# A change to a kernel

A Trainium2 kernel in raw Bass. Each change is traced through the code before it is run; then its result is given, and at the end why.

## The inputs

From the reference program:

~~~python
D_MODEL = 1024
BATCH = 1
SEQ = 256
DEPTH = 2
GRID_W = 64
CTX_LEN = 256
EPS = 1e-6
ROPE_BASE = 10000.0
N_MOD = 9
A_HEADS = 4
A_QK = 32
A_V = 2 * A_QK
A_QCOLS = A_HEADS * 2 * A_QK
A_COLS = 2 * A_QCOLS + A_HEADS * A_V
A_SCALE = A_QK ** -0.5
Q_BLOCK = 128
B_HEADS = 4
B_KV_HEADS = 2
B_DIM = 64
WINDOW = 128
BLOCK = 128
B_QCOLS = B_HEADS * B_DIM
B_KCOLS = B_KV_HEADS * B_DIM
B_COLS = B_QCOLS + 2 * B_KCOLS
B_SCALE = B_DIM ** -0.5
C_HEADS = 8
C_HEAD_DIM = 64
C_INNER = C_HEADS * C_HEAD_DIM
C_GROUPS = 2
C_STATE = 64
C_CONV = 5
CHUNK = 128
C_XBC = C_INNER + 2 * C_GROUPS * C_STATE
C_COLS = C_INNER + C_XBC + 2 * C_HEADS
IN_COLS = A_COLS + B_COLS + C_COLS
MIX_WIDTH = A_HEADS * A_V + B_HEADS * B_DIM + C_INNER
D_FF = 2816
kernel_name = 'hybrid_dit_diffattn_swa_ssd_macaron'
~~~

The reference program's inputs, by name, type and shape:

~~~text
x: float32 [1, 256, 1024]
c: float32 [1, 1024]
ctx: float32 [1, 256, 1024]
c_ctx: float32 [1024]
w_mod: float32 [2, 1024, 9216]
b_mod: float32 [2, 9216]
norm_ffn1: float32 [2, 1024]
ffn1_w13: float32 [2, 1024, 5632]
ffn1_w2: float32 [2, 2816, 1024]
norm_mix: float32 [2, 1024]
w_in: float32 [2, 1024, 2576]
w_out: float32 [2, 1024, 1024]
qn_a: float32 [2, 32]
kn_a: float32 [2, 32]
lam_q1: float32 [2, 32]
lam_k1: float32 [2, 32]
lam_q2: float32 [2, 32]
lam_k2: float32 [2, 32]
subln_a: float32 [2, 64]
qn_b: float32 [2, 64]
kn_b: float32 [2, 64]
sink_b: float32 [2, 4]
conv_w: float32 [2, 5, 768]
conv_b: float32 [2, 768]
dt_bias: float32 [2, 2, 8]
a_log: float32 [2, 2, 8]
d_skip: float32 [2, 8]
gnorm_c: float32 [2, 512]
norm_ffn2: float32 [2, 1024]
ffn2_w13: float32 [2, 1024, 5632]
ffn2_w2: float32 [2, 2816, 1024]
~~~

## The kernel

This version passes the check below. Parts that the changes do not touch are left out, as marked.

~~~python
import math
from contextlib import ExitStack
import numpy as np
import concourse.bass as bass
from concourse import mybir
F32 = mybir.dt.float32
F32R = mybir.dt.float32r
ALU = mybir.AluOpType
ACT = mybir.ActivationFunctionType
AX_X = mybir.AxisListType.X
LN_EXP_SET = 6
P = 128
DEPTH = 2
D_MODEL = 1024
KT = D_MODEL // P
LAT = 256
CTX = 256
T = LAT + CTX
TT = T // P
EPS = 1e-6
D_FF = 2816
PAIRS = D_FF // 256
# ... lines 23 to 33 left out
GRID_W = 64
DROP = -(2.0 ** 100)
DT_MIN = 1.0e-37
MOD_TILES = 72
# ... lines 38 to 47 stand in the diff
def constants():
    k, masks = np.zeros((P, N_CONST), np.float32), np.zeros((P, N_MASKS), np.float32)
    masks[:, M_ID:M_ID + P] = np.eye(P)
    i = np.arange(P)
    k[:, K_ID:K_ID + P] = np.eye(P)
    k[:, K_MEAN:K_MEAN + P] = 1.0 / D_MODEL
    k[:, K_BLK32:K_BLK32 + P] = (i[:, None] // 32 == i[None, :] // 32) / 32.0
    k[:, K_BLK64:K_BLK64 + P] = (i[:, None] // 64 == i[None, :] // 64) / 64.0
    k[:, K_C256:K_C256 + P] = 1.0 / 256
    t = np.arange(LAT)
    row, col = (t // GRID_W).astype(np.float32), (t % GRID_W).astype(np.float32)
    for dim, perm, cos, sin in ((32, K_PERMA, K_COSA, K_SINA), (64, K_PERMB, K_COSB, K_SINB)):
        q = dim // 4
        for m in range(P):
            if m % (2 * q) < q:
                k[m + q, perm + m] = -1.0
            else:
                k[m - q, perm + m] = 1.0
        inv = (np.float32(10000.0) ** (-np.arange(q, dtype=np.float32) / np.float32(q))).astype(np.float32)
        ar, ac = row[:, None] * inv, col[:, None] * inv
        ang = np.concatenate([ar, ar, ac, ac], axis=-1).T.astype(np.float32)
        k[:, cos:cos + LAT] = np.cos(ang)[i % dim]
        k[:, sin:sin + LAT] = np.sin(ang)[i % dim]
    for qt in range(2):
        far = np.abs(t[None, :] - (qt * P + i)[:, None]) > 128
        masks[:, M_WIN + qt * LAT:M_WIN + (qt + 1) * LAT] = np.where(far, DROP, 0.0)
    masks[:, M_TRI:M_TRI + P] = np.where(i[None, :] >= i[:, None], 0.0, DROP)
    masks[:, M_TRI + P:M_TRI + 2 * P] = np.where(i[None, :] <= i[:, None], 0.0, DROP)
    k[:, K_ONES:K_ONES + P] = 1.0
    k[:, K_EPS] = EPS
    k[:, K_SIGN] = np.where(i < 8, 1.0, -1.0)
# ... lines 79 to 85 stand in the diff
        def sb(scope, name, shape, dt=F32):
            return scope.enter_context(nc.sbuf_tensor(name, [P] + shape, dt))
        spill = nc.dram_tensor("x_spill", [P, KT * T], F32, kind="Internal").ap()
        tot_dram = nc.dram_tensor("decay_totals", [DEPTH, 16, TT], F32, kind="Internal").ap()
        ps = ctx.enter_context(nc.psum_tensor("ps", [P, 8, 512], F32))
        const = sb(ctx, "const", [N_CONST])
        cols = sb(ctx, "cols", [DEPTH, N_COLS])
        mod_t = sb(ctx, "mod_t", [2, DEPTH * MOD_TILES])
        mod_acc = sb(ctx, "mod_acc", [2, 4])
# ... lines 95 to 100 stand in the diff
        h_lo = sb(ctx, "h_lo", [KT, T], F32R)
        w_hi = sb(ctx, "w_hi", [3, UNIT], F32R)
        w_lo = sb(ctx, "w_lo", [3, UNIT], F32R)
        raw = sb(ctx, "raw", [2, UNIT])
        with ExitStack() as ffn:
            x_res = sb(ffn, "x_res", [KT, T])
            raw2 = sb(ffn, "raw2", [UNIT])
            cb = sb(ffn, "cb", [2, D_MODEL])
            a_hi = sb(ffn, "a_hi", [2, T], F32R)
            a_lo = sb(ffn, "a_lo", [2, T], F32R)
            sg = sb(ffn, "sg", [2, T])
            gu = sb(ffn, "gu", [2, T])
            mod_raw = sb(ffn, "mod_raw", [2, 2, D_MODEL])
            mod_prod = sb(ffn, "mod_prod", [2, D_MODEL])
# ... lines 115 to 120 stand in the diff
        cv = sb(mix, "cv", [6, T])
        qk = sb(mix, "qk", [7, T])
        vtok = sb(mix, "vtok", [TT, 384])
        with ExitStack() as s:
# ... lines 125 to 151 left out
        const_in_s, cols_in_s, x_in_s, cb_in_s = sem("const_in_s"), sem("cols_in_s"), sem("x_in_s"), sem("cb_in_s")
        raw_in = [sem(f"raw_in{i}") for i in range(3)]
        mix_in = [sem(f"mix_in{i}") for i in range(2)]
        sel_done, masks_in_s, masks_done = sem("sel_done"), sem("masks_in_s"), sem("masks_done")
# ... lines 156 to 161 stand in the diff
        sq_done, acc_done, mean_done, rstd_done, t_done, aff_done, h_hi_s, h_lo_s = (
            sem(n) for n in ("sq_done", "acc_done", "mean_done", "rstd_done", "t_done", "aff_done", "h_hi_s", "h_lo_s"))
        spilled, x_back, wo_evac, out_s = sem("spilled"), sem("x_back"), sem("wo_evac"), sem("out_s")
        pj_evac, pads, conv_step, cv_ready = sem("pj_evac"), sem("pads"), sem("conv_step"), sem("cv_ready")
        xt_mm, xt_evac, c_two_in = sem("xt_mm"), sem("xt_evac"), sem("c_two_in")
        row_act, row_dve, tot_out, etb_in = sem("row_act"), sem("row_dve"), sem("tot_out"), sem("etb_in")
        qmean, qrst, qk1, rv_mm, rv_evac, qcos, qsin = (
            sem(n) for n in ("qmean", "qrst", "qk1", "rv_mm", "rv_evac", "qcos", "qsin"))
        nwt_s = sem("nwt_s")
        xd_done, st_mm, st_step, st_done, st_zero = sem("xd_done"), sem("st_mm"), sem("st_step"), sem("st_done"), sem("st_zero")
        x_mm, ex_done, mt_done, ce_mm, cexp_done, hd_mm, y_step, z_silu, y_done = (
            sem(n) for n in ("x_mm", "ex_done", "mt_done", "ce_mm", "cexp_done", "hd_mm", "y_step", "z_silu", "y_done"))
        sc_mm, mx_done, nmx_done, exp_done, rc_step, a_done, tr_mm, at_evac, pv_mm, ot_evac = (
            sem(n) for n in ("sc_mm", "mx_done", "nmx_done", "exp_done", "rc_step", "a_done", "tr_mm", "at_evac", "pv_mm", "ot_evac"))
        fsq_done, fmean, frst, f_norm, mix_hi_s, mix_lo_s = (
            sem(n) for n in ("fsq_done", "fmean", "frst", "f_norm", "mix_hi_s", "mix_lo_s"))
        lam_s, lam_e, o_mm = sem("lam_s"), sem("lam_e"), sem("o_mm")
        tile_done, raw_copied, rows_zero = sem("tile_done"), sem("raw_copied"), sem("rows_zero")
# ... lines 180 to 190 left out
        def streams(nt):
            return range(nt // LAT)
        def c_(off, n=1):
            return const[:, off:off + n]
        def col(layer, off, n=1, p0=0, p1=P):
# ... lines 196 to 205 stand in the diff
        NT = len(TILES)
        def unit_of(g):
            return (g + 1) // 2 if g > 1 else 0
        def second_of_unit(g):
# ... lines 210 to 267 left out
        def score_bank(layer, e):
            return 2 + 2 * (e % 2) if e < first_b(layer) else 4 + e % 2
        def keys_of(qt):
            return (0, T) if qt < 2 else (LAT, CTX)
# ... lines 272 to 278 stand in the diff
        PARTS = NT // 2
        def mix_loads(layer, m):
            return layer * len(range(m % 2, MIX_UNITS, 2)) + m // 2 + 1
        def raw_of(slot):
            return raw2[:, :] if slot == 2 else raw[:, slot, :]
        block = ctx.enter_context(nc.Block())
        @block.sync
        def _(sp):
            def load(f, u_src, slot, turn):
                sp.wait_ge(lo_ready, 3 * turn + slot - 2)
                sp.dma_start(raw_of(slot), u_src).then_inc(raw_in[slot], 16)
            def load_ffn(f):
                base = ffn_base(f) // 3
# ... lines 292 to 297 stand in the diff
                    sp.dma_start(raw_of(1), ffn_in[f, 1]).then_inc(raw_in[1], 16)
                with sp.Fori(1, PAIRS) as i:
                    load(f, ffn_in[f, 3 * i - 1], 2, base + i - 1)
                    load(f, ffn_in[f, 3 * i], 0, base + i)
                    load(f, ffn_in[f, 3 * i + 1], 1, base + i)
                load(f, ffn_in[f, FFN_UNITS - 1], 2, base + PAIRS - 1)
            def load_mix(layer):
                base = mix_base(layer)
                for m in range(MIX_UNITS):
                    sp.wait_ge(lo_ready, base - 2 if m == 0 else base - 1 if m == 1 else base + m - 1)
                    if m == 3:
                        sp.wait_ge(t_done, 8 * (3 * layer + 2))
                        sp.dma_start(spill, x_res[:, :, :].rearrange("p k t -> p (k t)")).then_inc(spilled, 16)
                    if m < DT_UNIT:
                        sp.dma_start(raw[:, m % 2, :], proj_in[layer, m]).then_inc(mix_in[m % 2], 16)
                    elif m == DT_UNIT:
                        sp.dma_start(raw[:, m % 2, 0:P], dt_in[layer]).then_inc(mix_in[m % 2], 16)
                    elif m < PROJ_UNITS:
                        sp.dma_start(raw[:, m % 2, :], proj_in[layer, m - 1]).then_inc(mix_in[m % 2], 16)
                    else:
                        sp.dma_start(raw[:, m % 2, :], out_w_in[layer, m - PROJ_UNITS]).then_inc(mix_in[m % 2], 16)
                    if m == PROJ_UNITS + 1:
                        sp.wait_ge(hd_mm, 4 * (layer + 1))
                        sp.wait_ge(spilled, 16 * (layer + 1))
                        sp.dma_start(x_res[:, :, :].rearrange("p k t -> p (k t)"), spill).then_inc(x_back, 16)
# ... lines 323 to 334 stand in the diff
                load_ffn(2 * layer + 1)
            for d in range(KT):
                sp.wait_ge(y_evac, updated(3, PAIRS - 1, d))
                sp.dma_start(out[:, d, :], x_res[:, d, 0:LAT]).then_inc(out_s, 16)
            sp.wait_ge(out_s, 16 * KT)
        @block.gpsimd
        def _(pool):
            def load_piece(q):
                for half in range(2):
# ... lines 344 to 349 stand in the diff
                        with pool.Fori(lo, hi) as i:
                            load_piece(i + (q0 - lo))
                if f in LAST_PIECE:
                    load_piece(LAST_PIECE[f])
            def mixer_rows(layer):
# ... lines 355 to 358 left out
                pool.wait_ge(h_lo_s, 8 * (3 * layer + 2))
# ... lines 360 to 367 left out
                        pool.dma_start(c_two[64 * d:64 * d + 64, g, 0:nt], cv[64 * g:64 * g + 64, 5, 0:nt]).then_inc(c_two_in, 16)
                pool.wait_ge(tot_out, 16 * (layer + 1))
                for d in range(2):
# ... lines 371 to 378 stand in the diff
                        pool.wait_ge(mix_lo_s, 8)
                    for q in range(MOD_PRE[f][0], sum(MOD_PRE[f])):
                        load_piece(q)
# ... lines 382 to 385 left out
        def _(act):
# ... lines 387 to 390 left out
            def split(slot, f, i):
                act.wait_ge(raw_in[slot], 16 * (f * PAIRS + i) + 16)
                if not (f == 0 and isinstance(i, int) and i == 0):
                    act.wait_ge(unit_done, ffn_base(f) + 3 * i + slot - 2)
                act.activation(w_hi[:, slot, :], raw_of(slot), ACT.Copy).then_inc(hi_ready, 1)
            def split_mix(layer, m):
                n = P if m == DT_UNIT else UNIT
                act.wait_ge(mix_in[m % 2], 16 * mix_loads(layer, m))
                act.wait_ge(unit_done, mix_base(layer) + m - 2)
                act.activation(w_hi[:, m % 3, 0:n], raw[:, m % 2, 0:n], ACT.Copy).then_inc(hi_ready, 1)
# ... lines 401 to 405 left out
            def norm_square(n, d, nt, x_ready):
                act.wait_ge(*x_ready)
                if d == 0:
                    if n:
                        act.wait_ge(mean_done, n)
                    dst = n_acc[:, 0:nt]
                else:
                    if d < 3:
# ... lines 414 to 430 stand in the diff
                        act.activation(seg, seg, ACT.Identity, scale=abg[:, n, 0, s, d:d + 1],
# ... lines 432 to 437 stand in the diff
                        act.wait_ge(mul_done, 2 * (f * PAIRS + i) - 1 + m)
                    act.activation(sg[:, m, 0:nt], ps[:, m, 0:nt], ACT.Silu).then_inc(silu_done, 1)
            def round_product(f, i, nt):
                for m in range(2):
                    act.wait_ge(mul_done, 2 * (f * PAIRS + i) + m + 1)
                    act.activation(a_hi[:, m, 0:nt], gu[:, m, 0:nt], ACT.Copy).then_inc(act_hi_s, 1)
            def ffn_phase(f):
                nt, base = ffn_tokens(f), ffn_base(f)
                act.wait_ge(unit_done, base + 1)
                silu_gate(f, 0, nt)
                split(0, f, 1)
                act.wait_ge(unit_done, base + 2)
# ... lines 450 to 456 left out
                def turn(i, last=False):
                    act.wait_ge(unit_done, base + 3 * i)
                    silu_gate(f, i, nt)
                    split(2, f, i)
                    act.wait_ge(unit_done, base + 3 * i + 1)
# ... lines 462 to 465 left out
                    act.wait_ge(unit_done, base + 3 * i + 2)
# ... lines 467 to 528 left out
            def evacuate(layer, g):
                what, j = TILES[g]
# ... lines 531 to 614 left out
            def decay_rows(layer, part):
# ... lines 616 to 638 left out
                else:
                    act.wait_ge(row_act, ra + 8)
                    act.activation(x_rows[0:16, :], r[0], ACT.Copy).then_inc(row_act, 1)
            def attention(layer, what, e):
                nt, b = out_tokens(layer), att_base(layer)
                if what == "ot":
                    last = [i for i, (kind, h, qt) in enumerate(att_items(layer)) if (0 if kind == "A" else 2) + h // 2 == e][-1]
                    act.wait_ge(pv_mm, (b + last + 1) // 2)
                    act.activation(ao[:, e, 0:nt], ps[:, 7, 0:nt], ACT.Copy).then_inc(ot_evac, 1)
# ... lines 648 to 662 left out
                    x.then_inc(exp_done, 1)
                else:
                    act.wait_ge(tr_mm, b + e + 1)
                    if e >= 4:
# ... lines 667 to 683 stand in the diff
                ffn_phase(2 * layer + 1)
        @block.vector
        def _(dve):
            stt, tt, ts = dve.scalar_tensor_tensor, dve.tensor_tensor, dve.tensor_scalar
            def split(slot, f, i):
                dve.wait_ge(hi_ready, ffn_base(f) + 3 * i + slot + 1)
                tt(w_lo[:, slot, :], raw_of(slot), w_hi[:, slot, :], ALU.subtract).then_inc(lo_ready, 1)
            def split_mix(layer, m):
                n = P if m == DT_UNIT else UNIT
                dve.wait_ge(hi_ready, mix_base(layer) + m + 1)
                tt(w_lo[:, m % 3, 0:n], raw[:, m % 2, 0:n], w_hi[:, m % 3, 0:n], ALU.subtract).then_inc(lo_ready, 1)
# ... lines 695 to 699 left out
            def mod_tile(q, j, first=False):
                if j == 0:
                    if not first:
                        dve.wait_ge(mod_put, q)
                if j % 2 == 0:
                    dve.wait_ge(mod_in_s[j // 2], 16 * q + 16)
                for s in range(2):
                    if not (first and j == 0):
                        dve.wait_ge(mod_step, 8 * q + 2 * j + s - 1)
                    dve.tensor_tensor_reduce(mod_prod[:, s], mod_raw[:, j // 2, j % 2], cb[:, s, :], 1.0, 0.0, ALU.mult,
# ... lines 710 to 716 stand in the diff
                        mod_tile(q, j, first=(q == 0))
            derived = [0]
            def chained(ins):
                derived[0] += 1
                ins.then_inc(derive_s, 1)
# ... lines 722 to 728 stand in the diff
                    return mod_t[:, :, t0:t0 + KT], b.unsqueeze(1).to_broadcast([P, 2, KT])
                if what == "ab":
                    m, b = chunk(0)
                    chained(tt(abg[:, n, 1], m, b, ALU.add))
                    m, b = chunk(1)
                    chained(tt(abg[:, n, 0], m, b, ALU.add))
                    w = cols[:, layer, C_NORM + k * KT:C_NORM + (k + 1) * KT].unsqueeze(1).to_broadcast([P, 2, KT])
                    chained(stt(out=abg[:, n, 0], in0=abg[:, n, 0], scalar=1.0, in1=w, op0=ALU.add, op1=ALU.mult))
                else:
                    m, b = chunk(2)
                    chained(tt(abg[:, n, 2], m, b, ALU.add))
                    if k != 1:
                        chained(ts(abg[:, n, 2], abg[:, n, 2], 0.5, None, ALU.mult))
            def add_square(n, d, nt):
                dve.wait_ge(sq_done, 8 * n + d + 1)
                if d >= 2:
                    dve.wait_ge(acc_done, 7 * n + d - 1)
                tt(n_acc[:, 0:nt], n_acc[:, 0:nt], n_t[:, d % 2, 0:nt], ALU.add).then_inc(acc_done, 1)
            def norm_rest(n, nt, late=()):
                def remainder(d):
                    dve.wait_ge(h_hi_s, 8 * n + d + 1)
                    tt(h_lo[:, d, 0:nt], n_t[:, d % 2, 0:nt], h_hi[:, d, 0:nt], ALU.subtract).then_inc(h_lo_s, 1)
                dve.wait_ge(acc_done, 7 * n + 7)
                dve.wait_ge(rstd_done, 2 * n + 2)
                for d in range(KT):
                    if d >= 2:
                        dve.wait_ge(h_lo_s, 8 * n + d - 1)
                    tt(n_t[:, d % 2, 0:nt], x_res[:, d, 0:nt], n_rstd[:, 0:nt], ALU.mult).then_inc(t_done, 1)
                    if d >= 1:
                        remainder(d - 1)
                    if d >= KT - len(late):
                        late[d - KT + len(late)]()
                remainder(KT - 1)
            def product(f, i, nt):
                for m in range(2):
                    dve.wait_ge(silu_done, 2 * (f * PAIRS + i) + m + 1)
                    if not (f == 0 and isinstance(i, int) and i == 0):
                        dve.wait_ge(act_lo_s, 2 * (f * PAIRS + i) - 1 + m)
                    tt(gu[:, m, 0:nt], ps[:, 2 + m, 0:nt], sg[:, m, 0:nt], ALU.mult).then_inc(mul_done, 1)
                for m in range(2):
                    dve.wait_ge(act_hi_s, 2 * (f * PAIRS + i) + m + 1)
                    tt(a_lo[:, m, 0:nt], gu[:, m, 0:nt], a_hi[:, m, 0:nt], ALU.subtract).then_inc(act_lo_s, 1)
# ... lines 771 to 776 left out
            def ffn_phase(f):
                nt, base = ffn_tokens(f), ffn_base(f)
                n = NORM_OF_FFN[f]
                def after_last(m):
                    if f % 2 == 0:
                        split_mix(f // 2, m)
                    elif f < 3:
# ... lines 784 to 790 stand in the diff
                split(0, f, 1)
                dve.wait_ge(unit_done, base + 2)
                product(f, 0, nt)
                split(1, f, 1)
# ... lines 795 to 797 left out
                def down(i, units, add_n=None, piece=None, gate_split=None):
                    for d in range(KT):
                        if d < KT - 1:
                            dve.wait_ge(down_done, (f * PAIRS + i) * (KT - 1) + d + 1)
                        else:
                            dve.wait_ge(unit_done, units)
# ... lines 804 to 976 left out
            def states(layer, what, k):
                def half(d, c):
# ... lines 979 to 1026 left out
            def attention(layer, what, e):
# ... lines 1028 to 1030 left out
                if what == "mx":
# ... lines 1032 to 1037 left out
                    else:
# ... lines 1039 to 1041 left out
                        tt(sm[:, 2:3], sm[:, 1:2], lam[:, 88 + h:89 + h], ALU.min).then_inc(nmx_done, 1)
# ... lines 1043 to 1048 left out
                if e == 0:
                    dve.wait_ge(lam_e, layer + 1)
                    stt(out=lam[:, 68:69], in0=lam[:, 67:68], scalar=-lam_init(layer), in1=lam[:, 66:67],
                        op0=ALU.add, op1=ALU.subtract).then_inc(lam_s, 1)
                    dve.wait_ge(lam_s, LAM_STEPS * (layer + 1))
                dve.wait_ge(exp_done, b + e + 1)
                if kind == "A":
# ... lines 1056 to 1058 left out
                    stt(out=p0, in0=p1, scalar=sm[:, 8:9], in1=p0, op0=ALU.mult, op1=ALU.add).then_inc(a_done, 1)
                else:
                    step(tt(sm[:, 6:7], sm[:, 4:5], sm[:, 5:6], ALU.add))
                    step(dve.reciprocal(sm[:, 7:8], sm[:, 6:7]))
                    ts(p0, p0, sm[:, 7:8], None, ALU.mult).then_inc(a_done, 1)
            def group_norm(layer, what, k):
# ... lines 1065 to 1067 left out
                for i, dst, src in MIXED[k]:
                    x = (zs if k < 2 else ao)[:, src, 0:nt]
                    if what == "no":
                        gain = col(layer, C_GNORM + src) if k < 2 else lam[:, 69:70]
                        stt(out=x, in0=x, scalar=gain, in1=f_r[:, k % 2, 0:nt], op0=ALU.mult, op1=ALU.mult).then_inc(f_norm, 1)
                    else:
                        dve.wait_ge(mix_hi_s, 8 * layer + i + 1)
# ... lines 1075 to 1093 stand in the diff
                ffn_phase(2 * layer + 1)
        @block.tensor
        def _(pe):
            def mm3(dst, slot, wsl, hk, nt, first, last):
                hi, lo = hk
                pe.matmul(dst, w_hi[:, slot, wsl], hi, start=first, stop=False)
                pe.matmul(dst, w_hi[:, slot, wsl], lo, start=False, stop=False)
                return pe.matmul(dst, w_lo[:, slot, wsl], hi, start=False, stop=last)
            def hk(k, nt):
                return h_hi[:, k, 0:nt], h_lo[:, k, 0:nt]
            def split_ready(slot, turn):
                pe.wait_ge(lo_ready, 3 * turn + slot + 1)
            def two_tiles(slot, turn, bank, nt, n=None, ready=None):
                split_ready(slot, turn)
                for k in range(KT):
                    if n is not None:
                        pe.wait_ge(h_lo_s, 8 * n + k + 1)
                    for m in range(2):
                        last = mm3(ps[:, bank + m, 0:nt], slot, slice(256 * k + P * m, 256 * k + P * m + P), hk(k, nt), nt,
                                   k == 0, k == KT - 1)
# ... lines 1114 to 1127 stand in the diff
                        pe.wait_ge(y_evac, updated(f, i, d) - 4)
                        for m in range(2):
                            if d == 0:
                                pe.wait_ge(act_lo_s, 2 * (f * PAIRS + i) + m + 1)
                            last = mm3(ps[:, 4 + d % 4, 0:nt], slot, slice(1024 * m + P * d, 1024 * m + P * d + P),
                                       (a_hi[:, m, 0:nt], a_lo[:, m, 0:nt]), nt, m == 0, m == 1)
                        last.then_inc(down_done if d < KT - 1 else unit_done, 1)
                def turn(i):
                    pe.wait_ge(silu_done, 2 * (f * PAIRS + i))
                    two_tiles(2, b3 + i - 1, 0, nt)
                    down(0, b3 + i, i - 1)
                    pe.wait_ge(mul_done, 2 * (f * PAIRS + i))
# ... lines 1140 to 1200 left out
            def project(layer, g, ks):
                u, m = mix_base(layer) + unit_of(g), (g + 1) % 2
                what, i = TILES[g]
# ... lines 1204 to 1356 left out
            def out_part(layer, m, part):
# ... lines 1358 to 1371 left out
                ends = part in ("Ob", "Of")
                for k in ks:
                    first = k == 4
                    x = mm3(ps[:, m % 4, 0:nt], u % 3, slice(256 * k + P * (m % 2), 256 * k + P * (m % 2) + P), hk(k, nt), nt,
# ... lines 1376 to 1382 stand in the diff
                ffn_phase(2 * layer + 1)
def layouts(a):
    f = np.ascontiguousarray
    def tile_cols(v, n):
        return np.moveaxis(v.reshape(v.shape[:-1] + (n, P)), -1, 0)
    def unit(w):
        return w.reshape(KT, P, 256).transpose(1, 0, 2).reshape(P, UNIT)
# ... lines 1390 to 1395 stand in the diff
            gate = [unit(w13[:, 256 * i:256 * i + 256]) for i in range(PAIRS)]
            up = [unit(w13[:, D_FF + 256 * i:D_FF + 256 * i + 256]) for i in range(PAIRS)]
            down = [w2[256 * i:256 * i + 256].reshape(2, P, D_MODEL).transpose(1, 0, 2).reshape(P, UNIT) for i in range(PAIRS)]
            order = [gate[0], up[0]]
            for i in range(1, PAIRS):
# ... lines 1401 to 1403 left out
    cols = np.concatenate([np.arange(x0, x0 + 768), np.arange(768)]
# ... lines 1405 to 1408 left out
    def layer_cols(layer):
        def g(name):
            return a[name][layer]
        def every(v):
            return np.broadcast_to(v[None, :], (P, v.shape[0]))
        def rep(v):
            return np.tile(v, P // v.shape[0])[:, None]
        rows16 = [np.tile(g(name).reshape(16), 8)[:, None] for name in ("dt_bias", "a_log")]
        return np.concatenate(
            [tile_cols(g(n), KT) for n in ("norm_ffn1", "norm_mix", "norm_ffn2")] + [tile_cols(g("b_mod"), MOD_TILES)]
# ... lines 1419 to 1428 stand in the diff
    from concourse.bass_utils import run_bass_kernel_spmd
    arrays = layouts({k: np.asarray(v) for k, v in inputs.items()})
    nc = bacc.Bacc("TRN2", target_bir_lowering=False, num_devices=1)
# ... lines 1432 to 1437 left out
~~~

## The check

Each version is built for the chip and then run in the instruction-level simulator with its race detector on. The run must end, and the outputs must be finite and agree with the reference within bounds. A version can fail by a data race, a semaphore race, a deadlock, NaN or inf, wrong values, a read of memory that it has not written, or a refusal by the build. The simulator fills memory that was never written with NaN and refuses most reads of bytes that still belong to an earlier tile.

## Change 1, to the kernel above

~~~diff
--- before.py
+++ after.py
@@ -38,10 +38,10 @@
 MOD_PIECES = MOD_TILES // 4
 C_NORM, C_BMOD, C_GAIN, C_SUBLN, C_CONVW, C_CONVB = 0, 24, 96, 103, 104, 134
 RING = 6
-C_DSKIP, C_GNORM, C_SINK, C_DTB, C_ALOG, C_LAM, N_COLS = 140, 144, 148, 152, 153, 154, 282
-K_ID, K_MEAN, K_BLK32, K_BLK64, K_C256, K_PERMA, K_PERMB = (P * i for i in range(7))
-K_COSA, K_SINA, K_COSB, K_SINB = (7 * P + LAT * i for i in range(4))
-K_ONES, K_EPS, K_SIGN, K_BWD, K_FWD, N_CONST = 1920, 2048, 2049, 2050, 2051, 2052
+C_DSKIP, C_GNORM, C_SINK, C_DTB, C_ALOG, C_LAM, C_COND, N_COLS = 140, 144, 148, 152, 153, 154, 282, 298
+K_ID, K_MEAN, K_EPS, K_SIGN, K_BWD, K_FWD, N_FIRST = 0, P, 256, 257, 258, 259, 260
+K_BLK32, K_BLK64, K_C256, K_PERMA, K_PERMB, K_ONES = (N_FIRST + P * i for i in range(6))
+K_COSA, K_SINA, K_COSB, K_SINB, N_CONST = (N_FIRST + 6 * P + LAT * i for i in range(5))
 M_ID, M_WIN, M_TRI, N_MASKS = 0, 128, 640, 896
 def lam_init(layer):
     return 0.8 - 0.6 * math.exp(-0.3 * layer)
@@ -79,7 +79,7 @@
     k[:, K_BWD] = np.where(i < 8, 0.0, 1.0)
     k[:, K_FWD] = np.where(i < 8, 1.0, 0.0)
     return np.concatenate([k, masks], axis=1)
-def backbone(nc, x_in, c_in, const_in, cols_in, mod_in, ffn_in, proj_in, dt_in, out_w_in, out):
+def backbone(nc, x_in, c_in, const_in, cols_in, mod_in, scale_in, ffn_in, proj_in, dt_in, out_w_in, out):
     with ExitStack() as ctx:
         def sem(name):
             return ctx.enter_context(nc.semaphore(name))
@@ -95,6 +95,7 @@
         abg = sb(ctx, "abg", [3 * DEPTH, 3, 2, KT])
         small = sb(ctx, "small", [2, 16])
         lam = sb(ctx, "lam", [96])
+        cond = sb(ctx, "cond", [KT, 2])
         sel_r = sb(ctx, "sel_r", [8, P], F32R)
         const_r = sb(ctx, "const_r", [N_MASKS], F32R)
         h_hi = sb(ctx, "h_hi", [KT, T], F32R)
@@ -115,6 +116,7 @@
             n_acc = sb(ffn, "n_acc", [T])
             n_rstd = sb(ffn, "n_rstd", [T])
             n_t = sb(ffn, "n_t", [2, T])
+            scale_w = sb(ffn, "scale_w", [2, D_MODEL])
         mix = ctx.enter_context(ExitStack())
         xtok = sb(mix, "xtok", [TT, 512])
         st = sb(mix, "st", [TT, 512])
@@ -156,6 +158,8 @@
         hi_ready, lo_ready, unit_done = sem("hi_ready"), sem("lo_ready"), sem("unit_done")
         mod_in_s = [sem(f"mod_in{i}") for i in range(2)]
         mod_step, mod_put, derive_s = sem("mod_step"), sem("mod_put"), sem("derive_s")
+        scale_in_s, scale_mm = [sem("scale_in_s%d" % j) for j in range(4)], sem("scale_mm")
+        one_s, cond_rows, cond_cols, x_in_s2, const_rest = sem("one_s"), sem("cond_rows"), sem("cond_cols"), sem("x_in_s2"), sem("const_rest")
         cb_ready = sem("cb_ready")
         down_done = sem("down_done")
         silu_done, mul_done, act_hi_s, act_lo_s, y_evac = (sem(n) for n in ("silu_done", "mul_done", "act_hi_s", "act_lo_s", "y_evac"))
@@ -196,10 +200,9 @@
             return cols[p0:p1, layer, off:off + n]
         def updated(f, i, d):
             return (f * PAIRS + i) * KT + d + 1 + KT
-        MOD_START = (0, 4)
-        MOD_PRE = {0: (4, 2), 1: (16, 2)}
-        STRETCH = {0: [(1, PAIRS - 1, 6)], 1: [(1, PAIRS - 1, 18)], 2: [(1, 9, 28), (9, PAIRS - 1, None)], 3: [(1, PAIRS - 1, None)]}
-        LAST_PIECE = {0: 15, 1: 27}
+        MOD_PRE = {0: (2, 2), 1: (14, 2)}
+        STRETCH = {0: [(1, PAIRS - 1, 4)], 1: [(1, PAIRS - 1, 16)], 2: [(1, 9, 26), (9, PAIRS - 1, None)], 3: [(1, PAIRS - 1, None)]}
+        LAST_PIECE = {0: 13, 1: 25}
         RAW_OF = [("n", 0), ("n", 1), ("n", 2), ("n", 3), ("v", 0), ("v", 1), ("n", 4), ("n", 5), ("n", 6), ("v", 2)]
         TILES = [("cv", 0), ("cv", 1), ("dt", 0)] + [("cv", j) for j in range(2, 6)] + RAW_OF + [("z", j) for j in range(4)]
         TILE_AT = {t: g for g, t in enumerate(TILES)}
@@ -272,7 +275,8 @@
         NORM_OF_FFN = [0, 2, 3, 5]
         NORM_AFTER = [(1, T), (3, T), (4, T)]
         AFF_BASE = [2 * KT * n for n in range(6)]
-        DERIVED_AB = [3, 8, 12, 17, 22, 26]
+        DERIVED_AB = [12, 17, 21, 26, 31, 35]
+        FIRST_AB = [4, 4, 6, 6, 9, 9, 12, 12]
         LAM_STEPS = 7
         ROW_STEPS = 15
         ROW_ACTS = 10
@@ -292,6 +296,9 @@
                 if f == 0:
                     sp.dma_start(raw_of(0), ffn_in[f, 0]).then_inc(raw_in[0], 16)
                     sp.dma_start(raw_of(1), ffn_in[f, 1]).then_inc(raw_in[1], 16)
+                    sp.dma_start(raw_of(2)[:, 0:N_MASKS], const_in[:, N_CONST:N_CONST + N_MASKS]).then_inc(masks_in_s, 16)
+                    sp.dma_start(const[:, N_FIRST:N_CONST], const_in[:, N_FIRST:N_CONST]).then_inc(const_rest, 16)
+                    sp.wait_ge(masks_done, 1)
                 else:
                     sp.wait_ge(lo_ready, 3 * base)
                     sp.dma_start(raw_of(0), ffn_in[f, 0]).then_inc(raw_in[0], 16)
@@ -323,12 +330,11 @@
                 sp.wait_ge(mix_lo_s, 8 * (layer + 1))
                 if layer < DEPTH - 1:
                     sp.dma_start(cb[:, :, :], c_in.partition_broadcast(P)).then_inc(cb_in_s, 16)
-            sp.dma_start(cb[:, :, :], c_in.partition_broadcast(P)).then_inc(cb_in_s, 16)
-            sp.dma_start(x_res[:, :, :], x_in).then_inc(x_in_s, 16)
+            sp.dma_start(cb[0:1, :, :], c_in.unsqueeze(0)).then_inc(cb_in_s, 16)
             sp.dma_start(cols[:, :, :], cols_in).then_inc(cols_in_s, 16)
-            sp.dma_start(const[:, :], const_in[:, 0:N_CONST]).then_inc(const_in_s, 16)
-            sp.dma_start(sg[:, :, :].rearrange("p s t -> p (s t)")[:, 0:N_MASKS], const_in[:, N_CONST:N_CONST + N_MASKS]).then_inc(masks_in_s, 16)
-            sp.wait_ge(mod_step, 8)
+            sp.dma_start(const[:, 0:N_FIRST], const_in[:, 0:N_FIRST]).then_inc(const_in_s, 16)
+            sp.dma_start(x_res[:, 0:4, :], x_in[:, 0:4, :]).then_inc(x_in_s, 16)
+            sp.dma_start(x_res[:, 4:8, :], x_in[:, 4:8, :]).then_inc(x_in_s2, 16)
             for layer in range(DEPTH):
                 load_ffn(2 * layer)
                 load_mix(layer)
@@ -344,6 +350,16 @@
                     if not (isinstance(q, int) and q == 0):
                         pool.wait_ge(mod_step, 8 * q + 4 * half - 4)
                     pool.dma_start(mod_raw[:, half], mod_in[2 * q + half]).then_inc(mod_in_s[half], 16)
+            def scale_of(j):
+                return scale_w[:, j % 4, :] if j % 4 < 2 else (sg, gu)[j % 2][:, :, :].rearrange("p s t -> p (s t)")
+            def load_scale(j):
+                if j >= 4:
+                    pool.wait_ge(scale_mm, j - 3)
+                pool.dma_start(scale_of(j), scale_in[j]).then_inc(scale_in_s[j % 4], 16)
+            def load_half(q, half):
+                if q:
+                    pool.wait_ge(mod_step, 8 * q + 4 * half - 4)
+                pool.dma_start(mod_raw[:, half], mod_in[2 * q + half]).then_inc(mod_in_s[half], 16)
             def load_stretches(f):
                 for lo, hi, q0 in STRETCH[f]:
                     if q0 is not None:
@@ -371,8 +387,18 @@
                     src = tot_dram[layer, 8 * d:8 * d + 8].rearrange("h c -> (h c)")
                     pool.dma_start(etb[64 * d:64 * d + 64].rearrange("p h c -> p (h c)"),
                                    src.partition_broadcast(64)).then_inc(etb_in, 16)
-            for q in range(*MOD_START):
-                load_piece(q)
+            load_half(0, 0)
+            load_scale(0)
+            load_scale(1)
+            load_half(0, 1)
+            load_scale(2)
+            load_scale(3)
+            load_half(1, 0)
+            load_scale(4)
+            load_scale(5)
+            load_half(1, 1)
+            load_scale(6)
+            load_scale(7)
             for f in range(4):
                 if f in MOD_PRE:
                     if f == 1:
@@ -414,17 +440,17 @@
                         if n:
                             act.wait_ge(h_lo_s, 8 * n)
                     else:
-                        act.wait_ge(acc_done, 7 * n + d - 2)
+                        act.wait_ge(acc_done, 7 * n + d - 2 if n else d - 1)
                     dst = n_t[:, d % 2, 0:nt]
                 act.activation(dst, x_res[:, d, 0:nt], ACT.Square).then_inc(sq_done, 1)
-            def norm_rest(n, nt):
+            def norm_rest(n, nt, after={}):
                 table_ln_exp()
                 act.wait_ge(mean_done, n + 1)
                 act.activation(n_rstd[:, 0:nt], ps[:, 0, 0:nt], ACT.Ln, bias=c_(K_EPS)).then_inc(rstd_done, 1)
                 act.wait_ge(rstd_done, 2 * n + 1)
                 act.activation(n_rstd[:, 0:nt], n_rstd[:, 0:nt], ACT.Exp, scale=-0.5).then_inc(rstd_done, 1)
-                act.wait_ge(derive_s, DERIVED_AB[n])
                 for d in range(KT):
+                    act.wait_ge(derive_s, DERIVED_AB[n] if n else FIRST_AB[d])
                     act.wait_ge(t_done, 8 * n + d + 1)
                     for s in streams(nt):
                         seg = n_t[:, d % 2, s * LAT:(s + 1) * LAT]
@@ -432,6 +458,8 @@
                                        bias=abg[:, n, 1, s, d:d + 1]).then_inc(aff_done, 1)
                     act.wait_ge(aff_done, AFF_BASE[n] + len(streams(nt)) * (d + 1))
                     act.activation(h_hi[:, d, 0:nt], n_t[:, d % 2, 0:nt], ACT.Copy).then_inc(h_hi_s, 1)
+                    if d in after:
+                        after[d]()
             def silu_gate(f, i, nt):
                 for m in range(2):
                     if not (f == 0 and isinstance(i, int) and i == 0):
@@ -667,17 +695,21 @@
                         act.wait_ge(pv_mm, b // 2 + e // 2 - 1)
                     act.activation(a_t[:, e % 4, 0:nk // P, :], ps[:, 6, 0:nk].rearrange("p (c q) -> p c q", q=P),
                                    ACT.Copy).then_inc(at_evac, 1)
-            act.wait_ge(cb_in_s, 16)
+            act.wait_ge(cols_in_s, 16)
+            act.activation(cond[:, :, :].rearrange("p k s -> p (k s)"), cols[:, 0, C_COND:C_COND + 2 * KT], ACT.Silu).then_inc(cond_cols, 1)
             for s in range(2):
-                act.activation(cb[:, s, :], cb[:, s, :], ACT.Silu).then_inc(cb_ready, 1)
+                for part in range(2):
+                    act.wait_ge(cond_rows, 2 * s + part + 1)
+                    act.activation(cb[:, s, 512 * part:512 * part + 512], ps[:, 4 + 2 * s + part, :], ACT.Silu).then_inc(cb_ready, 1)
             for d in range(KT):
-                norm_square(0, d, T, (x_in_s, 16))
+                norm_square(0, d, T, (x_in_s2 if d >= 4 else x_in_s, 16))
+            split(0, 0, 0)
+            act.wait_ge(const_in_s, 16)
+            norm_rest(0, T, {1: lambda: split(1, 0, 0)})
             act.wait_ge(masks_in_s, 16)
-            act.activation(const_r[:, :], sg[:, :, :].rearrange("p s t -> p (s t)")[:, 0:N_MASKS], ACT.Copy).then_inc(masks_done, 1)
-            for slot in range(3):
-                split(slot, 0, 0)
-            act.wait_ge(const_in_s, 16)
-            norm_rest(0, T)
+            act.activation(const_r[:, :], raw_of(2)[:, 0:N_MASKS], ACT.Copy).then_inc(masks_done, 1)
+            split(2, 0, 0)
+            act.wait_ge(const_rest, 16)
             for layer in range(DEPTH):
                 ffn_phase(2 * layer)
                 mixer(layer)
@@ -710,7 +742,7 @@
                                              ALU.add, mod_acc[:, s, j:j + 1]).then_inc(mod_step, 1)
                 if j == 3:
                     dve.wait_ge(mod_step, 8 * q + 8)
-                    dve.tensor_copy(mod_t[:, :, bass.ds(4 * q, 4)], mod_acc[:, :, :]).then_inc(mod_put, 1)
+                    dve.tensor_copy(mod_t[:, :, bass.ds(4 * q + KT, 4)], mod_acc[:, :, :]).then_inc(mod_put, 1)
             def mod_pieces(q0, n):
                 for q in range(q0, q0 + n):
                     for j in range(4):
@@ -722,7 +754,7 @@
                 dve.wait_ge(derive_s, derived[0])
             def derive(n, what):
                 layer, k = n // 3, n % 3
-                dve.wait_ge(mod_put, MOD_PIECES * layer + 6 * k + (4 if what == "ab" else 6))
+                dve.wait_ge(mod_put, MOD_PIECES * layer + 6 * k + (4 if what == "ab" else 6) - 2)
                 def chunk(i):
                     t0 = layer * MOD_TILES + (3 * k + i) * KT
                     b = cols[:, layer, C_BMOD + (3 * k + i) * KT:C_BMOD + (3 * k + i + 1) * KT]
@@ -784,7 +816,7 @@
                         split(m, f + 1, 0)
                 if f in MOD_PRE:
                     if f == 1:
-                        dve.wait_ge(cb_ready, 4)
+                        dve.wait_ge(cb_ready, 6)
                 q0, cnt = MOD_PRE.get(f, (0, 0))
                 if cnt:
                     mod_pieces(q0, cnt // 2)
@@ -1075,19 +1107,68 @@
                         tt(h_lo[:, dst, 0:nt], x, h_hi[:, dst, 0:nt], ALU.subtract).then_inc(mix_lo_s, 1)
             mxb, rcb = [0], [0]
             dve.memset(small[:, :, :], 0.0).then_inc(y_evac, KT)
-            dve.wait_ge(cb_ready, 2)
-            mod_pieces(0, 1)
-            for d in range(1, KT):
-                add_square(0, d, T)
-            mod_pieces(1, MOD_START[1] - 1)
+            dve.memset(n_rstd[0:1, 0:P], 1.0).then_inc(one_s, 1)
+            def shift_half(g):
+                dve.wait_ge(mod_step, 4 * g + 4)
+                h = 2 * (g % 2)
+                b = cols[:, 0, C_BMOD + 2 * g:C_BMOD + 2 * g + 2].unsqueeze(1).to_broadcast([P, 2, 2])
+                chained(tt(abg[:, 0, 1, :, 2 * g:2 * g + 2], mod_acc[:, :, h:h + 2], b, ALU.add))
+            def scale_half(g):
+                dve.wait_ge(scale_mm, 2 * g + 2)
+                a = abg[:, 0, 0, :, 2 * g:2 * g + 2]
+                b = cols[:, 0, C_BMOD + KT + 2 * g:C_BMOD + KT + 2 * g + 2].unsqueeze(1).to_broadcast([P, 2, 2])
+                w = cols[:, 0, C_NORM + 2 * g:C_NORM + 2 * g + 2].unsqueeze(1).to_broadcast([P, 2, 2])
+                chained(tt(a, ps[:, 7, 4 * g:4 * g + 4].rearrange("p (k s) -> p s k", k=2), b, ALU.add))
+                chained(stt(out=a, in0=a, scalar=1.0, in1=w, op0=ALU.add, op1=ALU.mult))
+            def scaled(d):
+                dve.wait_ge(rstd_done, 2)
+                if d >= 2:
+                    dve.wait_ge(h_lo_s, d - 1)
+                tt(n_t[:, d % 2, :], x_res[:, d, :], n_rstd[:, :], ALU.mult).then_inc(t_done, 1)
+            def first_remainder(d):
+                dve.wait_ge(h_hi_s, d + 1)
+                tt(h_lo[:, d, :], n_t[:, d % 2, :], h_hi[:, d, :], ALU.subtract).then_inc(h_lo_s, 1)
+            dve.wait_ge(cb_ready, 4)
+            dve.wait_ge(cols_in_s, 16)
+            mod_tile(0, 0, first=True)
+            mod_tile(0, 1, first=True)
+            shift_half(0)
+            mod_tile(0, 2, first=True)
+            mod_tile(0, 3, first=True)
+            shift_half(1)
             split(0, 0, 0)
-            dve.wait_ge(cols_in_s, 16)
-            derive(0, "ab")
-            dve.wait_ge(const_in_s, 16)
+            scale_half(0)
+            scaled(0)
+            scaled(1)
+            scale_half(1)
+            first_remainder(0)
+            first_remainder(1)
+            split(1, 0, 0)
+            scaled(2)
+            scaled(3)
+            mod_tile(1, 0)
+            first_remainder(2)
+            mod_tile(1, 1)
+            first_remainder(3)
+            shift_half(2)
+            scale_half(2)
+            scaled(4)
+            scaled(5)
+            mod_tile(1, 2)
+            first_remainder(4)
+            mod_tile(1, 3)
+            first_remainder(5)
+            shift_half(3)
+            scale_half(3)
+            scaled(6)
+            scaled(7)
+            first_remainder(6)
+            first_remainder(7)
             for d in range(2):
                 tt(sel_r[:, :, 64 * d:64 * d + 64], c_(K_ID + 8 * d, 8).unsqueeze(2).to_broadcast([P, 8, 64]),
                    c_(K_ID + 32 + 8 * d, 8).unsqueeze(2).to_broadcast([P, 8, 64]), ALU.add).then_inc(sel_done, 1)
-            norm_rest(0, T, [lambda: split(1, 0, 0), lambda: split(2, 0, 0)])
+            split(2, 0, 0)
+            dve.wait_ge(const_rest, 16)
             for layer in range(DEPTH):
                 ffn_phase(2 * layer)
                 mixer(layer)
@@ -1114,14 +1195,13 @@
                 last.then_inc(unit_done, 1)
             def mean(n, nt):
                 pe.wait_ge(acc_done, 7 * n + 7)
-                if n == 0:
-                    pe.wait_ge(const_in_s, 16)
                 pe.matmul(ps[:, 0, 0:nt], c_(K_MEAN, P), n_acc[:, 0:nt], start=True, stop=True).then_inc(mean_done, 1)
             def ffn_phase(f):
                 nt, base = ffn_tokens(f), ffn_base(f)
                 b3, n = base // 3, NORM_OF_FFN[f]
-                two_tiles(0, b3, 0, nt, n)
-                two_tiles(1, b3, 2, nt)
+                if f > 0:
+                    two_tiles(0, b3, 0, nt, n)
+                    two_tiles(1, b3, 2, nt)
                 def down(slot, turn_, i):
                     split_ready(slot, turn_)
                     for d in range(KT):
@@ -1376,7 +1456,56 @@
                             first, ends and k == 3)
                 if ends:
                     x.then_inc(unit_done if m % 2 else o_mm, 1)
-            mean(0, T)
+            def condition_rows():
+                pe.wait_ge(one_s, 1)
+                pe.wait_ge(cb_in_s, 16)
+                for s in range(2):
+                    for part in range(2):
+                        pe.matmul(ps[:, 4 + 2 * s + part, :], n_rstd[0:1, 0:P], cb[0:1, s, 512 * part:512 * part + 512],
+                                  start=True, stop=True).then_inc(cond_rows, 1)
+            def first_mean():
+                pe.wait_ge(const_in_s, 16)
+                for d in range(KT):
+                    pe.wait_ge(sq_done, d + 1)
+                    pe.matmul(ps[:, 0, :], c_(K_MEAN, P), n_t[:, d % 2, :] if d else n_acc[:, :], start=(d == 0),
+                              stop=(d == KT - 1)).then_inc(mean_done if d == KT - 1 else acc_done, 1)
+            def scale_tile(j):
+                pe.wait_ge(scale_in_s[j % 4], 16 * (j // 4) + 16)
+                if j == 0:
+                    pe.wait_ge(cond_cols, 1)
+                    pe.wait_ge(cb_ready, 4)
+                w = scale_w[:, j % 4, :] if j % 4 < 2 else (sg, gu)[j % 2][:, :, :].rearrange("p s t -> p (s t)")
+                for k in range(KT):
+                    last = pe.matmul(ps[:, 7, 2 * j:2 * j + 2], w[:, P * k:P * k + P], cond[:, k, :], start=(k == 0), stop=(k == KT - 1))
+                last.then_inc(scale_mm, 1)
+            def first_pair(unit, k):
+                if k == 0:
+                    split_ready(unit, 0)
+                pe.wait_ge(h_lo_s, k + 1)
+                for m in range(2):
+                    last = mm3(ps[:, 2 * unit + m, :], unit, slice(256 * k + P * m, 256 * k + P * m + P), hk(k, T), T, k == 0, k == KT - 1)
+                if k == KT - 1:
+                    last.then_inc(unit_done, 1)
+            condition_rows()
+            first_mean()
+            for j in range(4):
+                scale_tile(j)
+            first_pair(0, 0)
+            first_pair(0, 1)
+            scale_tile(4)
+            scale_tile(5)
+            first_pair(1, 0)
+            first_pair(1, 1)
+            first_pair(0, 2)
+            first_pair(1, 2)
+            first_pair(0, 3)
+            first_pair(1, 3)
+            scale_tile(6)
+            scale_tile(7)
+            for k in range(4, KT):
+                for unit in range(2):
+                    first_pair(unit, k)
+            pe.wait_ge(const_rest, 16)
             for layer in range(DEPTH):
                 ffn_phase(2 * layer)
                 mixer(layer)
@@ -1390,6 +1519,8 @@
     x = np.concatenate([a["x"][0], a["ctx"][0]], axis=0).T.reshape(KT, P, T).transpose(1, 0, 2)
     c = np.concatenate([a["c"], a["c_ctx"][None]], axis=0)
     mod = a["w_mod"].transpose(0, 2, 1).reshape(DEPTH * MOD_TILES // 2, 2, P, D_MODEL).transpose(0, 2, 1, 3)
+    mod = np.delete(mod, np.s_[KT // 2:KT], axis=0)
+    scale = a["w_mod"][0][:, D_MODEL:2 * D_MODEL].reshape(KT, P, KT, P).transpose(2, 1, 0, 3).reshape(KT, P, D_MODEL)
     ffn = []
     for layer in range(DEPTH):
         for w13, w2 in ((a["ffn1_w13"][layer], a["ffn1_w2"][layer]), (a["ffn2_w13"][layer], a["ffn2_w2"][layer])):
@@ -1419,10 +1550,11 @@
             + [rep(g(n)) for n in ("qn_a", "qn_a", "kn_a", "kn_a", "qn_b", "qn_b", "kn_b", "subln_a")]
             + [g("conv_w").reshape(CONV, 6, P).transpose(2, 1, 0).reshape(P, 6 * CONV), tile_cols(g("conv_b"), 6)]
             + [np.repeat(g("d_skip"), 64).reshape(4, P).T, tile_cols(g("gnorm_c"), 4), every(g("sink_b"))] + rows16
-            + [every(g(n)) for n in ("lam_q1", "lam_q2", "lam_k1", "lam_k2")], axis=1)
+            + [every(g(n)) for n in ("lam_q1", "lam_q2", "lam_k1", "lam_k2")]
+            + [c.reshape(2, KT, P).transpose(2, 1, 0).reshape(P, 2 * KT)], axis=1)
     params = np.stack([layer_cols(layer) for layer in range(DEPTH)], axis=1)
     assert params.shape == (P, DEPTH, N_COLS)
-    return {"x_in": f(x), "c_in": f(c), "const_in": constants(), "cols_in": f(params), "mod_in": f(mod),
+    return {"x_in": f(x), "c_in": f(c), "const_in": constants(), "cols_in": f(params), "mod_in": f(mod), "scale_in": f(scale),
             "ffn_in": f(np.stack(ffn)), "proj_in": f(proj), "dt_in": f(dt), "out_w_in": f(outw)}
 def kernel(**inputs):
     import concourse.bacc as bacc
~~~

### Trace

1. Hunks in order.
 - Constants: K_* offsets move, `N_FIRST` is 260, and `C_COND` widens cols to 298.
 - Signature gains `scale_in`. SBUF gains `cond` and `scale_w`.
 - New semaphores: `scale_in_s[4]`, `scale_mm`, `one_s`, `cond_rows`, `cond_cols`, `x_in_s2`, `const_rest`.
 - MOD_PRE, STRETCH and LAST_PIECE shift down by 2. `DERIVED_AB` rises by 9 and `FIRST_AB` is new.
 - SP: masks go into raw2, const is split, c goes to one row, x is split.
 - Pool: `load_half` and `load_scale` into scale_w, sg and gu.
 - ACT: first-norm waits, silu from PSUM banks 4-7, late masks.
 - DVE: `mod_t` offset of KT, `derive` wait of -2, `cb_ready` 6, hand-ordered prologue.
 - PE: `condition_rows`, `first_mean`, `scale_tile` (bank 7), `first_pair` (banks 0-3).
 - Host: scale columns deleted from mod, `scale` built, cond columns appended.

2. Constant layout. N_CONST = 260 + 768 + 1024 = 2052, as before. K_ID, K_MEAN, K_EPS and K_SIGN..K_FWD lie below 260. The early readers use K_MEAN (PE after `const_in_s`), K_EPS (ACT after it) and K_ID for sel_r. DVE lost its own `const_in_s` wait. `scaled(0)` waits `rstd_done` 2, which ACT raises after its `const_in_s` wait, so sel_r is ordered. `const_rest` is awaited by ACT, DVE and PE before the layers.

3. Space. Persistent: const 8208, cols 2384, mod_t 1152, mod_acc 32, abg 1152, small 128, lam 384, cond 64, sel_r 4096, const_r 3584, h 32768, w 49152, raw 16384, giving 119488. The ffn scope: x_res 16384, raw2 8192, cb 8192, a 8192, sg+gu 8192, mod_raw 16384, mod_prod 8192, n_acc 2048, n_rstd 2048, n_t 4096, scale_w 8192, giving 90112. The total is 209600 against about 208 KiB, so it fits. The mixer total cannot be formed, but only 192 bytes were added to it.

4. Condition rows. `memset(n_rstd[0:1, 0:P], 1.0)` precedes `one_s`, and `cb_in_s` covers row 0. Four K=1 fp32 matmuls fill banks 4,5,6,7. ACT waits `cond_rows` 1..4 and overwrites exactly the cb quarter whose matmul completed. DVE waits `cb_ready` 4 before reading. After the reload the total is 6 if the unprinted reload adds 2, as the old 2 to 4 did. Closed.

5. First mean. Square d=0 goes to n_acc, d=1.. to n_t[d%2]. PE raises `acc_done` for d=0..6, which gives 7, and `mean_done` at d=7. ACT at d=3 waits `acc_done` 2, so matmul 1 has released n_t[1]; at d=7 it waits 6, so matmul 5 is done. `mean(1)` then waits 14, matching DVE's seven additions. Closed.

6. Derive counts. Order: shift0 1, shift1 2, scale0 3-4, scale1 5-6, shift2 7, scale2 8-9, shift3 10, scale3 11-12. `FIRST_AB` 4,4,6,6,9,9,12,12 is exact, and every later `DERIVED_AB` entry is +9. Closed.

7. Mod pieces. With q=0, `mod_tile(0,0..1)` brings `mod_step` to 4, as `shift_half(0)` asks; q=1 gives 12 and 16. `mod_put` 1 gates `mod_tile(1,0)`. Copies land at mod_t 8..15 for q=0,1 (never read for norm 0) and 16 for q=2. The last q is 33, ending at 132+8+4 = 144. STRETCH ranges are 4-12, 16-24, 26-33. `np.delete` removes pairs 4..7, tiles 8..15. Closed.

8. Scale math. `scale[j,p,k,o]` gives lhsT = w[:, 128k:128k+128], and cond[:,k,:] is [P,2]; the output columns 2j, 2j+1 hold the two streams. The rearranged read of 4g..4g+3 agrees. DVE takes one PSUM input and one SBUF input, which is legal. The slots scale_w[0], scale_w[1], sg, gu each have their own semaphore; load 4 waits `scale_mm` 1 and load 7 waits 4. Closed.

9. Could the prologue deadlock? Pool's `load_half(1,0)` needs `mod_step` 4, available before any scale. PE's scale 4,5 sit behind `h_lo_s` 2, which needs scales 0-3 only. Scale 6,7 sit behind `h_lo_s` 4, which needs no later scale. SP's `masks_done` wait needs raw 0 and 1 only, both issued earlier. ACT's `split(1,0,0)` after d=1 precedes DVE's `split(1,0,0)`, and DVE's `scaled(2)` follows. No cycle.

10. Raw2 reuse: the masks DMA, ACT's copy, `masks_done`, then SP's unit load whose `lo_ready` wait is 0. The new `masks_done` wait orders that pair. Banks 0-3: ACT's Ln read of bank 0 precedes `h_lo_s` 1, so `first_pair(0,0)` follows it.

11. Bank 7. `ps[:, 7, 2 * j:2 * j + 2]` puts all eight scale tiles into one bank, all 128 partitions. DVE reads `ps[:, 7, 4 * g:4 * g + 4]` after `dve.wait_ge(scale_mm, 2 * g + 2)`. What holds PE off bank 7 during `scale_half(0)`? That read needs `scale_mm` 2. PE continues straight into `scale_tile(2)` and `scale_tile(3)`, which wait only on `scale_in_s[2]` and `[3]`. No DVE increment gates them, and DVE does not wait for 4 until `scale_half(1)`. So a TensorE write at columns 4..7 and a VectorE read of columns 0..3 in the same bank are unordered.

12. The other pairs. `scale_half(1)` waits 4, and tiles 4,5 come after `h_lo_s` 2, raised later on DVE: ordered. `scale_half(2)` waits 6; tiles 6,7 need only `h_lo_s` 4, raised by `first_remainder(3)` before `scale_half(2)`: unordered again. `scale_half(3)` waits 8, and bank 7 next takes `down` after `h_lo_s` 8: ordered.

13. Does disjointness of columns excuse it? The Trainium skill's PSUM page says two engines on one bank and quadrant collide even at disjoint columns, and that semaphores must guard by bank. Data and bits would not suffer otherwise: `start` clears bits, not data. In time, DVE usually reaches `scale_half(0)` after eight long reductions, so the overlap may not happen on a given schedule; a detector judging by order would still report it.

14. Weighing. Counts, slots, space and layouts hold. The one fault is the unguarded bank 7 between `scale_tile(2)`/`(3)` and `scale_half(0)`, and between tiles 6,7 and `scale_half(2)`. If the detector looks at bytes only, the version would pass. The forecast leans to a PSUM bank conflict, with real doubt.

Verdict before the run: it fails with a data race (chance of passing: 47 in 100).

### Result

The version failed with a data race.

~~~text
PsumBankConflict: PSUM bank conflict (core 0): PE WRITE(ps) and the earlier DVE READ(ps) both use PSUM bank 7, partitions 0-31, and nothing orders them: the earlier instruction is DVE instruction #23 and engine PE is only synchronized with DVE instructions through #2.
Prior Instruction I-2434 : DVE TensorTensor wait:S[scale_mm]>=2 out=[dt.float32@abg_set:[[288, 128], [8, 2], [1, 2]]] in=[dt.float32@ps_set+3584:[[4096, 128], [1, 2], [2, 2]], dt.float32@cols_set+32:[[596, 128], [0, 2], [1, 2]]] op=AluOpType.add  update:S[derive_s]++1
Current Instruction I-5366 :  PE Matmult wait:S[scale_in_s2]>=16 out=[dt.float32@ps_set+3588:[[4096, 128], [1, 2]]] in=[dt.float32@cond_set:[[16, 128], [1, 2]], dt.float32@sg_set:[[1024, 128], [1, 128]]] start_tensor_calc=True stop_tensor_calc=False tile_size=(128, 128) tile_position=(0, 0) 
~~~

## Trying a fix

Step 11 names this fault, and step 12 its twin: I-5366 is `scale_tile(2)` writing bank 7, I-2434 the read in `scale_half(0)` after `scale_mm` 2, DVE instruction #23. A bank per pair cures both; banks 4 to 6 are free after `cb_ready` 4.

~~~diff
--- before.py
+++ after.py
@@ -1119,5 +1119,5 @@
                 b = cols[:, 0, C_BMOD + KT + 2 * g:C_BMOD + KT + 2 * g + 2].unsqueeze(1).to_broadcast([P, 2, 2])
                 w = cols[:, 0, C_NORM + 2 * g:C_NORM + 2 * g + 2].unsqueeze(1).to_broadcast([P, 2, 2])
-                chained(tt(a, ps[:, 7, 4 * g:4 * g + 4].rearrange("p (k s) -> p s k", k=2), b, ALU.add))
+                chained(tt(a, ps[:, 4 + g, 4 * g:4 * g + 4].rearrange("p (k s) -> p s k", k=2), b, ALU.add))
                 chained(stt(out=a, in0=a, scalar=1.0, in1=w, op0=ALU.add, op1=ALU.mult))
             def scaled(d):
@@ -1477,5 +1477,5 @@
                 w = scale_w[:, j % 4, :] if j % 4 < 2 else (sg, gu)[j % 2][:, :, :].rearrange("p s t -> p (s t)")
                 for k in range(KT):
-                    last = pe.matmul(ps[:, 7, 2 * j:2 * j + 2], w[:, P * k:P * k + P], cond[:, k, :], start=(k == 0), stop=(k == KT - 1))
+                    last = pe.matmul(ps[:, 4 + j // 2, 2 * j:2 * j + 2], w[:, P * k:P * k + P], cond[:, k, :], start=(k == 0), stop=(k == KT - 1))
                 last.then_inc(scale_mm, 1)
             def first_pair(unit, k):
~~~

`scale_half(g)` reads bank 4 + g only after both tiles of its pair, and no later tile writes there. PE waits `cb_ready` 4 before tile 0, so ACT has left banks 4 to 7. The `down` matmuls come after `h_lo_s` 8, which follows all four reads. No count or space changes. What remains is a second fault hidden behind the first, in left-out lines such as the later use of `cb_ready` or the mixer's aliases. Chance of passing: 86 in 100.

The patched version passed the check.

The run confirms that both edits together pass; neither was tried alone, no message named tiles 6 and 7, and the patched version was not run on a chip. The patch cures the fault by placement, adds no wait and gives up no part of the change. Another mend would be later reads: `scale_half(0)` waiting for `scale_mm` 4 and `scale_half(2)` for 8. The forecast's "What remains is a second fault hidden behind the first" was a guess about left-out lines, and the run found no such fault.

## Why change 1 failed

The rule that decides is bank × quadrant, not address, in the message and on the Trainium skill's PSUM page: disjoint columns still conflict. Before the change the first norm's scale came from vector reductions held in SBUF, so these lines used no PSUM bank.

On a chip an actual overlap raises PSUM_COLLISION and mostly corrupts the read, by the same page; whether this kernel's timing overlaps there was not run.

The trace in hindsight. The forecast was right, and step 11 decided it. Step 14's doubt, whether the detector looks at bytes only, is settled: it reports by bank.

Step 9 is false in "SP's `masks_done` wait needs raw 0 and 1 only". ACT raises `masks_done` after `norm_rest(0, ...)`, whose last trip waits `derive_s` 12 and `t_done` 8, so it needs all eight scale tiles, both x halves and the masks load as well. Its no-deadlock result stands, since none of those needs a later SP load.

Step 13's timing remark was a guess; the message lists the DVE read as the earlier access. Step 12's second fault, tiles 6 and 7 against `scale_half(2)`, is absent from the patched version: bank 7 against bank 6. Step 4 leaned on the `cb_ready` increments after the reload, which are not printed; SP's reload of `cb` itself is printed in the diff.

To carry over. When several small matmul results are packed into one PSUM bank and read out in parts, check that each part's read is ordered against every access that another engine makes to the same bank and quadrant, not only against the writes to the columns it reads.
